# A change to a kernel

A Trainium2 kernel in raw Bass. Each change is traced through the code before it is run; then its result is given, and at the end why.

## The inputs

From the reference program:

~~~python
D_MODEL = 1024
BATCH = 1
SEQ = 512
DEPTH = 1
CHUNK = 64
Q_BLOCK = 128
NORM_EPS = 1e-6
MLA_HEADS = 8
MLA_Q_RANK = 384
MLA_KV_RANK = 256
MLA_NOPE = 64
MLA_ROPE = 32
MLA_QK_DIM = MLA_NOPE + MLA_ROPE
MLA_V = 64
ROPE_THETA = 10000.0
FOX_HEADS = 8
FOX_HEAD_DIM = 64
FOX_WIDTH = FOX_HEADS * FOX_HEAD_DIM
SSM_HEADS = 16
SSM_HEAD_DIM = 64
SSM_INNER = SSM_HEADS * SSM_HEAD_DIM
SSM_GROUPS = 2
SSM_STATE = 128
SSM_CONV = 4
SSM_XBC = SSM_INNER + 2 * SSM_GROUPS * SSM_STATE
D_FF = 2816
FFN_CONV = 3
N_BRANCH = 3
MLA_OUT = MLA_HEADS * MLA_V
MLA_IN = MLA_Q_RANK + MLA_KV_RANK + MLA_ROPE
FOX_IN = 3 * FOX_WIDTH + FOX_HEADS
SSM_IN = SSM_INNER + SSM_XBC + SSM_HEADS
GATE_IN = N_BRANCH * D_MODEL
D_IN = MLA_IN + FOX_IN + SSM_IN + GATE_IN
PLE_DIM = 256
BRANCH_WIDTH = D_MODEL // 2
N_BRANCH_2 = 4
SG_BLOCK = 128
SG_GROUPS = 4
SG_WIDTH = BRANCH_WIDTH
GLA_HEADS = 4
GLA_DK = 64
GLA_DV = BRANCH_WIDTH // GLA_HEADS
GLA_RANK = 16
GLA_TAU = 16.0
ATT_HEADS = 8
ATT_BAND = 9
def setup_inputs(seed=0):
    out = dict(first_inputs(seed))
    for name, value in second_inputs(seed + 1).items():
        if name != "x":
            out[name + "_2"] = value
    return out
def setup_inputs(seed=0):
    import zlib
    import numpy as np
    out = dict(_drawn_inputs(seed))
    spreads = {}
    factors = {'norm_mix_g': 3.041,
     'b_gate': 8.0,
     'mla_q_norm_g': 8.0,
     'mla_kv_norm_g': 8.0,
     'mla_q_gain': 8.0,
     'mla_k_gain': 8.0,
     'fox_q_gain': 8.0,
     'fox_k_gain': 8.0,
     'ssm_conv_b': 22.78,
     'ssm_D': 180.979,
     'ssm_norm_g': 20.242,
     'norm_ffn_g': 3.566,
     'ffn_conv_b': 7.219,
     'sg_ln_g_2': 42.073,
     'sg_ln_b_2': 172.765,
     'gla_b_a_2': 5.881,
     'gla_norm_g_2': 37.459,
     'conv_dw_b_2': 19.132,
     'conv_ln_g_2': 145.233,
     'conv_ln_b_2': 200.0,
     'b_gate_2': 29.6,
     'norm3_g_2': 200.0,
     'b_ple_gate_2': 200.0,
     'norm1_g_2': 2.783,
     'sg_b_2': 29.363,
     'gla_w_a2_2': 3.502,
     'att_rel_bias_2': 24.466,
     'norm2_g_2': 8.0,
     'p_2': 8.0,
     'w_ple_gate_2': 8.0,
     'w_ple_2': 8.0}
    for name, (base, spread) in spreads.items():
        noise = np.random.default_rng([zlib.crc32(name.encode()), seed]).standard_normal(out[name].shape)
        drawn = base * np.exp(spread * noise) if base else spread * noise
        out[name] = __import__('jax').numpy.asarray(drawn.astype(out[name].dtype))
    for name, factor in factors.items():
        out[name] = (out[name] * factor).astype(out[name].dtype)
    return out
~~~

## The kernel

This version passes the check below. Parts that the changes do not touch are left out, as marked.

~~~python
from contextlib import ExitStack
import numpy as np
import concourse.bass as bass
from concourse import mybir
F32 = mybir.dt.float32
F32R = mybir.dt.float32r
I32 = mybir.dt.int32
ALU = mybir.AluOpType
ACT = mybir.ActivationFunctionType
AX = mybir.AxisListType.X
P = 128
EPS = 1e-6
NEG = -1e30
STOP = None
STAGES = ["init", "mla", "ssm", "gates1", "wout1", "ffn1a", "down1a", "ffn1b", "down1b",
          "convin", "band", "sgu", "gla", "gates2", "wout2", "ff2a", "down2a", "ff2b", "down2b", "ple"]
def build(nc, A, out):
    S, DM = A["x"].shape[1:]
    NT = S // P
# ... lines 20 to 24 left out
    HD = 64
    SH = A["ssm_D"].shape[1]
# ... lines 27 to 34 left out
    STEPS = 4 * NT
    PAIR_BANK = 7
    LAG = 3
# ... lines 38 to 42 left out
    first, second = ([(n, *x) for x in branch_order(4)] for n in range(2))
    order = first + second + [(2, *x) for x in branch_order(8)]
# ... lines 45 to 50 left out
    with ExitStack() as ctx:
        def sb(name, shape, dt=F32):
# ... lines 53 to 68 left out
        AREA = 25600
# ... lines 70 to 75 left out
        arena = sb("arena", [P, AREA])
# ... lines 77 to 82 left out
        mask = sb("mask", [P, S])
# ... lines 84 to 130 left out
        def at(off, *shape, area=None):
            n = int(np.prod(shape))
            v = (arena if area is None else area)[:, off:off + n]
            if len(shape) == 1:
                return v
            names = "abcd"[:len(shape)]
            return v.rearrange(f"p ({' '.join(names)}) -> p {' '.join(names)}",
                               **{c: s for c, s in zip(names, shape)})
        def bc(ap, shape):
            return ap.to_broadcast(shape)
        pe_done = sem("pe_done")
# ... lines 142 to 194 left out
        pairs_out = sem("pairs_out")
# ... lines 196 to 230 left out
        conv_scaled = sem("conv_scaled")
        conv_root_ready = sem("conv_root_ready")
        xw_ready = sem("xw_ready")
        xd_ready = sem("xd_ready")
        ssm_rs = sem("ssm_rs")
        ple_gates_ready = sem("ple_gates_ready")
        rel_dram = nc.dram_tensor("rel_dram", [HEADS, 640], F32, kind="Internal").ap()
        col = {}
        place = []
        def param(name, ap, n):
            start = place[-1][1] + place[-1][2] if place else 0
            if start // P != (start + n - 1) // P:
                start = (start // P + 1) * P
            place.append((ap, start, n))
            col[name] = start
        def turned(s):
            return s - s % 2 if s // 2 % NT < 2 else s
# ... lines 248 to 255 stand in the diff
        def by_tile(*places):
            return [v[:, 0:2 * (t + 1) * P] for t, v in enumerate(places)]
        def heads_p():
# ... lines 259 to 272 stand in the diff
        param("b_gate", krows("b_gate"), 3 * KT)
        param("q_g", krows("mla_q_norm_g"), QR // P)
        param("kv_g", krows("mla_kv_norm_g"), KVR // P)
        param("ssm_b", krows("ssm_conv_b"), 12)
        param("ssm_w", A["ssm_conv_w"].rearrange("l t (k p) -> (l t k) p", p=P), 48)
        param("ssm_g", krows("ssm_norm_g"), KT)
        param("ffn_g", krows("norm_ffn_g"), KT)
        param("norm1", krows("norm1_g_2"), KT)
        for j in range(3):
            param(f"ffn_w{j}", A["ffn_conv_w"][:, j, :].rearrange("l (k p) -> (l k) p", p=P), 2 * FT)
        param("ffn_b", krows("ffn_conv_b"), 2 * FT)
        param("gla_g", krows("gla_norm_g_2"), 4)
        param("gla_b", krows("gla_b_a_2"), 2)
        param("dw_b", krows("conv_dw_b_2"), 4)
        param("dw_w", A["conv_dw_w_2"].rearrange("l t (k p) -> (l t k) p", p=P), 31 * 4)
        param("cl_g", krows("conv_ln_g_2"), 4)
        param("cl_b", krows("conv_ln_b_2"), 4)
        param("b_gate2", A["b_gate_2"].rearrange("l n (k p) -> (l n k) p", p=P), 4 * KT)
# ... lines 291 to 318 left out
        def freed(ins, name):
            ins.then_inc(bank_free[HOME[name][0]], 1)
        def taken(eng, name):
            eng.wait_ge(bank_free[HOME[name][0]], HOME[name][1] + 1)
# ... lines 323 to 331 left out
        def _(pe):
            parts = [0]
            def bank(name, counted=True, pinned=None, hold=False):
                if pinned is None:
                    pinned = ring.pop(0)
                    if not hold:
                        ring.append(pinned)
                HOME[name] = (pinned, uses[pinned])
                if counted:
                    DONE[name] = len(DONE) + 1
                slab_of[name] = len(slabs) - 1
                if uses[pinned]:
                    pe.wait_ge(bank_free[pinned], uses[pinned])
                uses[pinned] += 1
                return ps[pinned]
# ... lines 347 to 355 left out
            def product(out_, st, mv, first, last):
                pe.matmul(out_, st[0], mv[0], start=first, stop=False)
                pe.matmul(out_, st[0], mv[1], start=False, stop=False)
                return pe.matmul(out_, st[1], mv[0], start=False, stop=last)
            def gemm_f(name, w, kt, c0, tiles, src, n0=0, between=None):
                for c in range(tiles):
                    b = bank((name, n0 + c))
                    for k in range(kt):
                        sl = slice(c0 + c * P, c0 + (c + 1) * P)
                        mm = product(b[:, :], [x[:, k, sl] for x in w], src(k), k == 0, k == kt - 1)
                    mm.then_inc(pe_done, 1)
                    if between is not None and c == tiles // 2 - 1:
                        between()
            def gemm_t(name, w, kt, c0, n, src, half=0):
                for t in range(NT):
                    b = bank((name, t, half))
                    for k in range(kt):
                        mm = product(b[:, 0:n], src(k, t), [x[:, k, c0:c0 + n] for x in w], k == 0, k == kt - 1)
                    mm.then_inc(pe_done, 1)
            def gemm_t_long(name, full, c0, src, half=0, k0=0, kn=None, between=None):
# ... lines 376 to 378 left out
                for ks in starts:
# ... lines 380 to 383 left out
                    for t in range(NT):
                        if ks == 0:
                            banks.append(bank((name, t, half), counted=False, hold=between is not None))
                        for k in range(kt):
                            mm = product(banks[t][:, :], src(ks + k, t), [x[:, k, :] for x in w],
                                         ks + k == 0, last_slab and k == kt - 1)
                        if last_slab:
                            mm.then_inc(pe_done, 1)
                            DONE[name, t, half] = len(DONE) + 1
                        elif t == NT - 1:
                            mm.then_inc(slab_part, 1)
# ... lines 395 to 419 left out
            def gemm_f_by_halves(name, w, tiles, between=None):
                banks = [bank((name, c), counted=False) for c in range(tiles)]
                for half in range(2):
# ... lines 423 to 427 left out
                    for k in range(KT):
                        normed(k, half)
                        for c in range(tiles):
                            mm = product(banks[c][:, cols], [x[:, k, c * P:(c + 1) * P] for x in w],
                                         [HH[:, k, cols], HL[:, k, cols]], k == 0, k == KT - 1)
                            if half == 1 and k == KT - 1:
                                mm.then_inc(pe_done, 1)
                                DONE[name, c] = len(DONE) + 1
            def pair(off, tiles):
# ... lines 437 to 442 left out
            def norm_half(half):
                tag, n, _ = norm_now
                pe.wait_ge(xn_ready, NT * n + 2 * half + 2)
                for i in range(KT // 2):
                    b = bank((tag, half, i))
# ... lines 448 to 452 left out
            def attention(tags, first, lhs, rhs, v, p, pts, ready, beside_scores=None):
                ring[:] = [b for b in ring if b != PAIR_BANK]
                steps = len(tags) * STEPS
                def turns(step):
                    tag, j, pair, t = step_of(tags, step)
                    for r in (2 * j, 2 * j + 1):
                        if turned(r) == r:
                            b, c = bank((tag, "PT", r)), 0
                        pe.wait_ge(odd_weights_ready if r % 2 else weights_ready, first + step + 1)
                        for kb in range(t + 1):
                            tr = pe.transpose(b[:, (c + kb) * P:(c + kb + 1) * P],
                                              weights(p, r)[:, kb * P:(kb + 1) * P], ident[:, :])
                        c = t + 1
                        if r == 2 * j + 1 or t >= 2:
                            tr.then_inc(pe_done, 1)
                def scores(step):
                    tag, j, pair, t = step_of(tags, step)
                    n = (t + 1) * P
                    if t == 0:
                        ready(tag, pair)
                    for odd in range(2):
                        b = bank((tag, "S", 2 * j + odd))
                        pe.matmul(b[:, 0:n], lhs(tag, 2 * pair + odd, t), rhs(tag, 2 * pair + odd, n),
# ... lines 476 to 515 stand in the diff
                b = bank((tag, which, h))
                for t in range(NT):
                    tr = pe.transpose(b[0:d, t * P:(t + 1) * P], src[:, t, h, 0:d], ident[:, :])
                tr.then_inc(pe_done, 1)
            def turn_heads(tag, which, src, d):
                for h in range(HEADS):
                    turn_head(tag, which, h, src, d)
            after_heads = [None]
            def pe_init():
                pe.wait_ge(consts, 1)
                pe.wait_ge(gain_in, 16)
                pe.transpose(bank("gain")[:, 0:KT], rows[0:KT, 0, :], ident[0:KT, 0:KT]).then_inc(pe_done, 1)
            def pe_mla():
                def first_parameters():
                    pe.wait_ge(first_params_in, 16 * (len(first_params) - 1))
                    pe.transpose(bank(("par", 0))[:, 0:P], rows[:, 0, :], ident[:, :]).then_inc(pe_done, 1)
                def parameters():
                    pe.wait_ge(params_in, 16 * (len(place) - len(first_params)))
                    for j in range(1, NPAR):
                        b = bank(("par", j))
# ... lines 536 to 547 left out
                cg = pair(2048, 5)
                taken(pe, ("c", 2))
                for half in range(2):
# ... lines 551 to 553 left out
                    if half == 0:
                        taken(pe, ("c", 5))
                        b = bank("kr")
# ... lines 557 to 560 left out
                        b = bank("cstat")
                        taken(pe, ("c", 4))
                        pe.wait_ge(square_sums, 2)
                        for j, k in enumerate((0, 3)):
                            for t in range(NT):
                                mm = pe.matmul(b[:, 4 * j + t:4 * j + t + 1], sq[:, k, t * P:(t + 1) * P],
                                               ones[:, 0:1], start=True, stop=True)
                        mm.then_inc(pe_done, 1)
# ... lines 569 to 575 left out
                turn_heads("mla", "QT", at(7168, NT, HEADS, DQ), DQ)
                gemm_t_long("fk", full, 1184, hnt)
                pe.wait_ge(heads_ready, 2)
                turn_heads("mla", "KT", at(10240, NT, HEADS, DQ), DQ)
                pe.wait_ge(f_ready, 1)
                b = bank("FT")
# ... lines 582 to 589 left out
                V = {"mla": at(13312, NT, 512), "fox": at(9280, NT, 512)}
                rows_of = {"mla": DQ, "fox": 66}
                def ready(tag, pair):
                    last = HEADS - 1 if tag == "mla" else 2 * pair + 1
                    taken(pe, (tag, "QT", last))
                    taken(pe, (tag, "KT", last))
                def turn_fox(step):
                    h, keys = divmod(step - NT, 2)
                    if 0 <= h < HEADS:
                        pe.wait_ge(heads_ready, 4)
                        if keys:
                            turn_head("fox", "KT", h, Kf, 66)
                        else:
                            turn_head("fox", "QT", h, Qf, 66)
                after_heads[0] = attention(
                    ("mla", "fox"), 0, lambda tag, h, t: QT[0:rows_of[tag], h, t * P:(t + 1) * P],
                    lambda tag, h, n: KT_[0:rows_of[tag], h, 0:n], lambda tag: V[tag], heads_p(), heads_pt(),
                    ready, turn_fox)
            def pe_ssm():
                acc = at(21512, 3, S)
                full = A["w_in"][0].rearrange("(k p) n -> p k n", p=P)
                def turn_conv(c):
                    pe.wait_ge(act_ready, c + 1)
                    b = bank(("xtok", c))
# ... lines 614 to 617 left out
                SS, EB = at(19456, S), at(25088, NT, P)
                gemm_t_long("z", full, 2216, hnt, 0, between=after_heads[0])
                gemm_t_long("z", full, 2728, hnt, 1)
                b = bank("ss")
# ... lines 622 to 625 left out
                b = bank("cdec")
                for t in range(NT):
                    mm = pe.matmul(b[:, t * SH:(t + 1) * SH], EB[0:SH, t, :], ident[0:SH, 0:SH],
                                   start=True, stop=True)
                mm.then_inc(pe_done, 1)
# ... lines 631 to 644 left out
                def yturn(t):
                    for half in range(2):
                        b = bank(("yT", t, half))
# ... lines 648 to 653 left out
                for t in range(NT):
                    tok = slice(t * P, (t + 1) * P)
                    b = bank(("cb", t))
                    for g in range(2):
                        mm = pe.matmul(b[:, g * P:(g + 1) * P], BC[:, g, tok], BC[:, 2 + g, tok],
                                       start=True, stop=True)
                    mm.then_inc(pe_done, 1)
                    def arow(q):
                        b = bank(("ai", t, q))
# ... lines 663 to 665 left out
                    if t > 0:
                        taken(pe, ("up", t - 1, 1))
                        for g in range(2):
                            b = bank(("yo", t, g))
                            pe.matmul(b[:, :], BC[:, 2 + g, tok], St[:, g * 512:(g + 1) * 512],
                                      start=True, stop=True).then_inc(pe_done, 1)
                    if t < NT - 1:
                        for g in range(2):
                            b = bank(("up", t, g))
# ... lines 675 to 682 left out
                    for q in range(4):
                        if q % 2 == 0:
                            b = bank(("yd", t, q // 2))
                        pe.wait_ge(mix_ready, 4 * t + q + 1)
                        for j in range(4):
                            h = 4 * q + j
                            mm = pe.matmul(b[:, (h % 8) * HD:(h % 8 + 1) * HD], M[:, (4 * t + q) % 3, j, :],
                                           xdt[:, h * HD:(h + 1) * HD], start=True, stop=True)
                        if q % 2 == 1:
                            mm.then_inc(pe_done, 1)
                        else:
                            mm.then_inc(yc_ready, 1)
# ... lines 695 to 739 left out
            def pe_wout(tag, name, need, off):
                mg = pair(off, KT)
# ... lines 742 to 750 left out
            def pe_down(tag, name, k0, kn, need):
                full = A[name][0].rearrange("(k p) n -> p k n", p=P)
                ht = pair(0, kn)
# ... lines 754 to 770 left out
            def pe_band():
# ... lines 772 to 782 left out
                after_heads[0] = attention(
                    ("band",), 2 * STEPS, lambda tag, h, t: QT[part(h), h // 2, t * P:(t + 1) * P],
                    lambda tag, h, n: KT_[part(h), h // 2, 0:n], lambda tag: at(12288, NT, 512), band_p(), band_pt(),
                    lambda tag, pair: taken(pe, ("av", NT - 1, 0)))
            def pe_gla():
# ... lines 788 to 792 left out
                def decays(t):
                    if t == 0:
                        pe.wait_ge(decay_in, 16)
                        taken(pe, ("gasm", 0))
                        for c in range(2):
                            b = bank(("la", c))
# ... lines 799 to 810 left out
                for c in range(2):
                    b = bank(("kd", c))
# ... lines 813 to 817 left out
                def updates(c0):
                    taken(pe, ("kd", 1))
                    taken(pe, ("gv", NT - 1, 0))
                    for c in range(c0, c0 + 4, 2):
                        two = [bank(("upd", c)), bank(("upd", c + 1))]
                        for pair in range(2):
                            for j in range(2):
                                rs = slice(64 * j, 64 * j + 64)
                                mm = pe.matmul(two[j][:, pair * 256:(pair + 1) * 256],
                                               kz[rs, c // 2, j, pair * P:(pair + 1) * P],
                                               v[rs, c // 2, pair * 256:(pair + 1) * 256], start=True, stop=True)
                                if pair == 1:
                                    mm.then_inc(pe_done, 1)
                banks = [bank(("gr", t, 0), counted=False) for t in range(NT)]
                for ks in (0, 4):
                    w = slab(4, 512, full[:, ks:ks + 4, 2048:2560])
                    for t in range(NT):
                        for k in range(4):
                            mm = product(banks[t][:, :], hnt(ks + k, t), [x[:, k, :] for x in w],
                                         ks + k == 0, ks + k == KT - 1)
                        if ks == 4:
                            mm.then_inc(gr_done, 1)
                    if ks == 0:
                        mm.then_inc(slab_part, 1)
# ... lines 842 to 850 left out
                def outputs(t):
                    b = bank(("go", t))
                    taken(pe, ("upd", 2 * t + 1))
                    for h in range(4):
                        for j in range(2):
                            c = 2 * t + j
                            mm = pe.matmul(b[64 * j:64 * j + 64, h * P:(h + 1) * P],
                                           qz[:, h, c * 64:(c + 1) * 64], st[:, c, h // 2, :],
                                           start=True, stop=True)
                    mm.then_inc(pe_done, 1)
                updates(4)
                outputs(0)
                outputs(1)
                gate_slab("G2", 0, "g", 0, 0)
                outputs(2)
                outputs(3)
                gate_slab("G2", 0, "g", 0, 1)
                o = at(22528, NT, 512)
                banks = [bank(("goT", k)) for k in range(4)]
# ... lines 870 to 875 left out
            def pe_sgu():
# ... lines 877 to 879 left out
                b = bank("swT")
# ... lines 881 to 890 left out
                for g in range(4):
                    b = bank(("mx", g))
                    for t in range(NT):
                        mm = pe.matmul(b[:, t * P:(t + 1) * P], v[:, t, g * P:(g + 1) * P], swT[:, g, :],
                                       start=True, stop=True)
                    mm.then_inc(pe_done, 1)
# ... lines 897 to 905 left out
            def column_sums(name, src, nth):
                b = bank(name)
# ... lines 908 to 917 left out
            def pe_ple():
                pt, pin = pair(0, 2), at(24576, NT, 256)
                full = A["w_ple_gate_2"][0].rearrange("(k p) n -> p k n", p=P)
                def beside(t):
                    if t == 1:
                        norm_half(1)
                    if t == 3:
                        pe.wait_ge(ple_in, 16)
                        for k in range(2):
                            b = bank(("pT", k))
# ... lines 928 to 933 left out
                for half in (1, 0):
                    for t in range(NT):
                        b = bank(("pp", t, half))
                        for k in range(2):
                            mm = product(b[:, :], [x[:, k, t * P:(t + 1) * P] for x in pt],
                                         [x[:, k, 512 * half:512 * half + 512] for x in w], k == 0, k == 1)
                        mm.then_inc(pe_done, 1)
                slab_read()
                ws = [slab(4, 512, full[:, 0:4, 512:1024])]
                for t in range(NT):
                    b = bank(("pg", t, 1))
                    for k in range(KT):
                        if t == 0 and k == 4:
                            ws.append(slab(4, 512, full[:, 4:8, 512:1024]))
                        mm = product(b[:, :], hnt(k, t), [x[:, k % 4, :] for x in ws[k // 4]], k == 0, k == KT - 1)
                    mm.then_inc(pe_done, 1)
                slab_read()
            program = {
                "init": lambda: (pe_init(), norm("n1", 0)), "mla": pe_mla,
# ... lines 953 to 1005 left out
                    sp.wait_ge(x_ready, NT + t + 1)
                    sp.dma_start(dst[:, t, :], X[:, t, :]).then_inc(out_done, 16)
                sp.wait_ge(out_done, 16 * NT)
        def boundary(eng, own, k):
            eng.drain().then_inc(own, 1)
            eng.wait_ge(pe_done, stage_done[k])
            for end in (scalar_end, vector_end, gpsimd_end):
                if end is not own:
                    eng.wait_ge(end, k + 1)
        @block.gpsimd
        def _(pool):
            chain = [0]
            def link(ins):
                chain[0] += 1
                ins.then_inc(pool_chain, 1)
                pool.wait_ge(pool_chain, chain[0])
            def chunk_mask():
# ... lines 1023 to 1029 stand in the diff
                                   base=0, pattern=[[-1, P]], channel_multiplier=1).then_inc(mask_ready, 1)
                attention(0, 2 * STEPS, heads_p())
            def pool_init():
                pool.memset(hb[:, 7:8], 1.0).then_inc(one_in, 1)
                pool.memset(rows[:, :, :], 0.0).then_inc(rows_zero, 1)
                pool.dma_start(at(0, 320)[0:HEADS, :], A["att_rel_bias_2"][0]).then_inc(rel_in, 16)
                link(pool.memset(ident[:, :], 0.0))
                link(pool.affine_select(out=ident[:, :], in_=ident[:, :], compare_op=ALU.not_equal, fill=1.0,
                                        base=0, pattern=[[-1, P]], channel_multiplier=1))
                link(pool.memset(ones[:, :], 1.0))
                link(pool.affine_select(out=tri[:, :], in_=ones[:, :], compare_op=ALU.is_ge, fill=0.0,
                                        base=0, pattern=[[1, P]], channel_multiplier=-1))
                chunk_mask()
                pool.memset(hb[:, 6:7], EPS)
                for i in range(ROPE // 2):
                    last = pool.memset(invf[:, i:i + 1], float(np.float32(1.0) / np.float32(
                        np.float32(10000.0) ** (np.float32(2 * i) / np.float32(ROPE)))))
                last.then_inc(consts, 1)
            def pool_ssm():
# ... lines 1049 to 1052 left out
                HQ = [P, SH, HD]
                def hv(ap):
                    return ap.rearrange("p (h d) -> p h d", d=HD)
# ... lines 1056 to 1083 left out
            def attention(first, steps, p):
                for step in range(steps):
                    pool.wait_ge(sums_inverted, first + step + 1)
                    s = 2 * (step % STEPS) + 1
                    pool.tensor_scalar(weights(p, s), weights(p, s), rowinv[:, s:s + 1], None, ALU.mult)\
# ... lines 1089 to 1098 left out
            def pool_convin():
                taken(pool, ("ai", NT - 1, 3))
                link(pool.memset(mask[:, :], 0.0))
                pool.memset(mask[64:P, S - 64:S], -NEG).then_inc(mask_ready, 1)
# ... lines 1103 to 1108 left out
            program = {"init": lambda: (pool_init(), pool_norm1()), "mla": pool_heads, "band": lambda: attention(2 * STEPS, STEPS, band_p()), "ssm": pool_ssm, "ffn1a": pool_ffn1, "gla": pool_gla, "convin": pool_convin}
# ... lines 1110 to 1114 left out
        def _(act):
# ... lines 1116 to 1118 left out
            def split(upto):
                while made[0] < min(upto + 1, len(slabs)):
# ... lines 1121 to 1123 left out
                    act.activation(WH[:, j % RING, 0:n], W[:, j % RING, 0:n], ACT.Copy).then_inc(slab_hi, 1)
                    made[0] += 1
            def split_piece(j, q):
# ... lines 1127 to 1130 left out
                ins = act.activation(WH[:, j % RING, sl], W[:, j % RING, sl], ACT.Copy)
# ... lines 1132 to 1157 left out
            def act_norm(n, gain, tag=None):
                def evict(half):
                    cols = slice(half * S // 2, (half + 1) * S // 2)
                    for k in range(KT):
                        b = use(act, (f"n{n + 1}", half, k // 2))
                        act.activation(HH[:, k, cols], b[:, k % 2 * 256:k % 2 * 256 + 256], ACT.Copy,
# ... lines 1164 to 1183 left out
                for t in range(NT):
                    if t == NT - 1:
                        evict(0)
                    taken(act, (tag, t, 1))
                    square(t, n)
                split(slab_of[tag, 0, 1] + 2)
                evict(1)
            def attention(tags, first, p, pts, beside_scores=None):
                steps = len(tags) * STEPS
                for now in range(steps + LAG):
                    if now < steps:
                        tag, j, pair, t = step_of(tags, now)
                        for s in (2 * j, 2 * j + 1):
                            taken(act, (tag, "S", s))
                            act.activation(weights(p, s), weights(p, s), ACT.Exp, bias=rowneg[:, s:s + 1],
                                           scale=-1.0, accum_out=rowsum[:, s:s + 1]).then_inc(probs_ready, 1)
                    step = now - LAG
# ... lines 1201 to 1210 stand in the diff
                b = use(act, (tag, "QT", h))
                freed(act.activation(dst[0:d, h, :], b[0:d, :], ACT.Copy, scale=gq[0:d, gcol:gcol + 1]), (tag, "QT", h))
            def act_turn(tag, dst, d, gcol):
                for h in range(HEADS):
                    act_turn_head(tag, h, dst, d, gcol)
            def act_mla():
                cg, sq = split_at(2048, 5, S), at(15360, 5, S)
                taken(act, ("par", 0))
                for i in range(5):
                    b = result(("c", i))
                    act.activation(sq[:, i, :], b[:, :], ACT.Square).then_inc(squares_in, 1)
                    act.activation(cg[:, i, :], b[:, :], ACT.Copy,
                                   scale=pcol("q_g", i) if i < 3 else pcol("kv_g", i - 3)).then_inc(hi_ready, 1)
                    if i == 1:
                        split(slab_of["c", 2] + 1)
                        act.wait_ge(cos_arg, 1)
                        act.activation(hb[0:SH, 5:6], hb[0:SH, 2:3], ACT.Exp)
                        act.activation(cosin[:, :, :, :], cosin[:, :, :, :], ACT.Sin).then_inc(cos_done, 1)
                b = result(("c", 5))
                freed(act.activation(at(1024, S)[0:96 + SH, :], b[0:96 + SH, :], ACT.Copy), ("c", 5))
                split(slab_of["c", 5] + 2)
                root(stat[:, 0:8])
                Q, K, V = at(7168, NT, HEADS, DQ), at(10240, NT, HEADS, DQ), at(13312, NT, HEADS, HD)
# ... lines 1234 to 1242 left out
                for half in range(2):
                    for t in range(NT):
# ... lines 1245 to 1247 left out
                        act.activation(K[:, t, hs, 0:NOPE], bv[:, :, 0:NOPE], ACT.Copy, scale=stat[:, 4 + t:5 + t])
                        freed(act.activation(V[:, t, hs, :], bv[:, :, NOPE:P], ACT.Copy, scale=stat[:, 4 + t:5 + t]), ("ukv", t, half))
# ... lines 1250 to 1263 left out
                for t in range(NT):
                    b = result(("fq", t, 0))
                    freed(act.activation(Qa[:, t, :, 0:HD], b[:, :].rearrange("p (h d) -> p h d", h=HEADS), ACT.Copy), ("fq", t, 0))
                split(slab_of["fk", 0, 0])
                act_turn("mla", at(15360, HEADS, S), DQ, 0)
# ... lines 1269 to 1272 left out
                for t in range(NT):
                    b = result(("fk", t, 0))
                    freed(act.activation(Ka[:, t, :, 0:HD], b[:, :].rearrange("p (h d) -> p h d", h=HEADS), ACT.Copy), ("fk", t, 0))
# ... lines 1276 to 1280 left out
                for t in range(NT):
                    b = result(("fv", t, 0))
                    freed(act.activation(V2[:, t, :], b[:, :], ACT.Copy), ("fv", t, 0))
# ... lines 1284 to 1286 left out
                def beside_scores(step):
                    h, keys = divmod(step - NT, 2)
                    if 0 <= h < HEADS and not keys:
                        act_turn_head("fox", h, at(15360, HEADS, S), 66, 2)
                    if 24 <= step < 28:
                        split_piece(slab_of["z", 0, 0], step % 4)
                attention(("mla", "fox"), 0, heads_p(), heads_pt(), beside_scores)
            def fox_squares(T):
                Tv = T.rearrange("p t h d -> p (t h) d")[:, :, 0:HD]
                act.activation(beside(2112, 3 * HEADS, HD), Tv[:, 0:3 * HEADS], ACT.Square)
                act.activation(at(6656, HEADS, HD), Tv[:, 3 * HEADS:], ACT.Square).then_inc(head_squares, 1)
# ... lines 1298 to 1301 left out
            def act_ssm():
# ... lines 1303 to 1325 left out
                for c in range(12):
# ... lines 1327 to 1329 left out
                    freed(act.activation(raw[:, c % 2, 3:3 + S], b[:, :], ACT.Copy), ("xbc", c))
# ... lines 1331 to 1349 left out
                def scale(t):
                    act.wait_ge(ssm_rs, t + 1)
                    act.activation(xt[:, t, :], xt[:, t, :], ACT.Copy, scale=stat[:, t:t + 1]).then_inc(yn_ready, 1)
# ... lines 1353 to 1373 left out
            def rows_high(tag, n):
# ... lines 1375 to 1381 left out
                for k in range(kt):
                    act.activation(in_tiles(ys[:, k, :]), whole_row(tag, n, k), ACT.Copy).then_inc(hi_ready, 1)
            def gate_out(tag, n, kind, cc, j):
# ... lines 1385 to 1399 left out
                for c in cs:
                    split(slab_of[((tag, "b", n, cc), c)] + 1)
                    if n == count - 1:
                        k = 4 * cc + c
                        act.wait_ge(sum_ready, sums + k + 1)
                        act.activation(mg[:, k, :], MG[:, k, :], ACT.Copy).then_inc(hi_ready, 1)
# ... lines 1406 to 1422 left out
            def act_ffn1(i0, i1):
# ... lines 1424 to 1429 left out
                def high(i):
                    act.wait_ge(prod_ready, i + 1)
                    act.activation(hh[:, i - i0, :], p[:, i % 2, :], ACT.Copy).then_inc(hi_ready, 1)
                for i in range(i0, i1 + 2):
                    if i < i1:
                        for c in range(2):
# ... lines 1436 to 1438 left out
                            freed(act.activation(raw[:, i % 2, c, 2:2 + S], b[:, :], ACT.Copy), (("up", i), c))
# ... lines 1440 to 1445 left out
            def act_band():
                QT, KT_, V = at(8192, 4, S), at(10240, 4, S), at(12288, NT, 512)
                for name, dst, sc in (("aq", QT, -HD ** -0.5), ("ak", KT_, 1.0)):
                    for c in range(4):
                        b = result((name, c))
                        src = backwards(b[:, :]) if name == "aq" else in_tiles(b[:, :])
                        freed(act.activation(in_tiles(dst[:, c, :]), src, ACT.Copy, scale=sc), (name, c))
                for t in range(NT):
                    b = result(("av", t, 0))
                    freed(act.activation(V[:, t, :], b[:, :], ACT.Copy), ("av", t, 0))
# ... lines 1456 to 1459 left out
            def act_gla():
                b = result(("gasm", 0))
                freed(act.activation(at(22528, S)[0:16, :], b[0:16, :], ACT.Copy), ("gasm", 0))
# ... lines 1463 to 1473 left out
                for t in range(NT):
                    b = result(("gv", t, 0))
                    freed(act.activation(v[:, t, :], b[:, :], ACT.Copy), ("gv", t, 0))
# ... lines 1477 to 1486 left out
                for c in range(2):
                    b = result(("gqk", 2 + c))
                    freed(act.activation(kd[:, c, :], b[:, :], ACT.Copy), ("gqk", 2 + c))
                act_conv_squares()
                for c in range(2):
                    b = result(("gqk", c))
                    for j in range(2):
                        rs = slice(64 * j, 64 * j + 64)
                        ins = act.activation(qz[rs, 2 * c + j, :], b[rs, :], ACT.Copy, scale=64 ** -0.5)
# ... lines 1496 to 1504 left out
                def squares(t):
                    b = use(act, ("go", t))
                    act.activation(at(10240, NT, 512)[:, t, :], b[:, :], ACT.Square)
                    freed(act.activation(at(22528, NT, 512)[:, t, :], b[:, :], ACT.Copy), ("go", t))
# ... lines 1509 to 1517 left out
                for k in range(4):
                    b = use(act, ("goT", k))
                    freed(act.activation(dst[:, k, :], b[:, :], ACT.Copy, scale=pcol("gla_g", k)), ("goT", k))
# ... lines 1521 to 1569 left out
            def act_ple():
# ... lines 1571 to 1575 left out
                for k in range(2):
                    b = use(act, ("pT", k))
                    act.activation(pt[:, k, :], b[:, :], ACT.Copy).then_inc(hi_ready, 1)
# ... lines 1579 to 1583 left out
                for t in range(NT):
                    b = use(act, ("pp", t, 1))
                    freed(act.activation(pps[:, t, :], b[:, :], ACT.Copy), ("pp", t, 1))
# ... lines 1587 to 1605 left out
            program = {
                "init": lambda: (act_init(), act_norm(0, "mix_g")), "mla": act_mla,
# ... lines 1608 to 1624 left out
        def _(dve):
# ... lines 1626 to 1677 left out
            def dve_tables():
# ... lines 1679 to 1706 left out
                for j, (name, sc) in enumerate((("mla_qg", -DQ ** -0.5), ("mla_kg", 1.0),
                                                ("fox_qg", -HD ** -0.5), ("fox_kg", 1.0))):
# ... lines 1709 to 1711 left out
                link(dve.memset(gq[HD:HD + 2, 2:3], -1.0))
                link(dve.memset(gq[HD:HD + 2, 3:4], 1.0))
# ... lines 1714 to 1768 left out
            def attention(tags, first, p, pts, mask, dst, beside_scores=None):
                steps = len(tags) * STEPS
                def least(step):
                    tag, j, pair, t = step_of(tags, step)
                    n = (t + 1) * P
                    for s in (2 * j, 2 * j + 1):
                        b = use(dve, (tag, "S", s))
                        if step >= 4:
                            was, i = step_of(tags, step - 4)[:2]
                            use(dve, (was, "PT", turned(2 * i + s % 2)))
                        freed(dve.tensor_tensor_reduce(out=weights(p, s), in0=b[:, 0:n],
                                                       in1=mask(tag, 2 * pair + s % 2)[:, S - n:S],
                                                       scale=1.0, scalar=3.0e38, op0=ALU.add, op1=ALU.min,
                                                       accum_out=rowneg[:, s:s + 1]), (tag, "S", s))
                def divide(step):
                    s = 2 * (step % STEPS)
                    dve.wait_ge(probs_ready, 2 * (first + step + 1))
                    dve.reciprocal(rowinv[:, s:s + 2], rowsum[:, s:s + 2]).then_inc(sums_inverted, 1)
                    dve.wait_ge(sums_inverted, first + step + 1)
                    dve.tensor_scalar(weights(p, s), weights(p, s), rowinv[:, s:s + 1], None, ALU.mult)\
                        .then_inc(weights_ready, 1)
                def copy_turned(step):
                    tag, j, pair, t = step_of(tags, step)
# ... lines 1792 to 1802 stand in the diff
                for now in range(steps + LAG + 2):
                    if now < steps:
                        least(now)
                    if 0 <= now - 1 < steps:
                        divide(now - 1)
                    if 0 <= now - LAG < steps:
                        copy_turned(now - LAG)
                    if now >= 2 * NT and now % NT == 0:
                        output(now - NT - 1)
                    if beside_scores is not None:
                        beside_scores(now)
            def head_norm(T, sq, d, col0, nth):
                Tv = T.rearrange("p t h d -> p (t h) d")[:, :, 0:d]
                sv = sq.rearrange("p (a d) -> p a d", d=d)
                st = stat2[:, col0:col0 + 32]
                dve.wait_ge(head_squares, nth)
                link(dve.tensor_reduce(st, sv, AX, ALU.add))
# ... lines 1820 to 1843 left out
            def dve_mla():
# ... lines 1845 to 1891 left out
                split(slab_of["fk", 0, 0])
                dve.wait_ge(soft_ready, 1)
                v, a = at(5632, S)[0:HEADS, :], at(6144, S)[0:HEADS, :]
                link(dve.scalar_tensor_tensor(v, v, 0.0, a, ALU.max, ALU.add))
                dve.tensor_tensor_scan(a, bc(ones[0:HEADS, 0:1], [HEADS, S]), v, 0.0, ALU.mult, ALU.subtract)\
                    .then_inc(f_ready, 1)
                split(slab_of["fk", 0, 0] + 1)
                fox_sums(0, 3)
                fox_scale(Qa, 0)
                dve_turn("mla", at(19456, HEADS, S), DQ, 1)
                b = use(dve, "FT")
                f = b[:, 0:NT * HEADS].rearrange("p (t h) -> p t h", t=NT)
                dve.tensor_copy(Qa[:, :, :, HD], f)
                freed(dve.tensor_scalar(Ka[:, :, :, HD + 1], f, -1.0, None, ALU.mult), "FT")
                dve.memset(Qa[:, :, :, HD + 1], 1.0)
                dve.memset(Ka[:, :, :, HD], 1.0)
                split(slab_of["fv", 0, 0])
                fox_sums(32, 4)
                fox_scale(Ka, 32)
                dve.wait_ge(mask_ready, 2)
                masks = {"mla": mask, "fox": at(11328, S)}
                def beside_scores(step):
                    h, keys = divmod(step - NT, 2)
                    if 0 <= h < HEADS and keys:
                        dve_turn_head("fox", h, at(19456, HEADS, S), 66, 3)
                    if 20 <= step < 24:
                        split_piece(slab_of["z", 0, 0] - 1, step % 4, True)
                    if 25 <= step < 29:
                        split_piece(slab_of["z", 0, 0], (step - 1) % 4)
                attention(("mla", "fox"), 0, heads_p(), heads_pt(), lambda tag, h: masks[tag],
                          {"mla": at(0, 4, S), "fox": at(2048, 4, S)}, beside_scores)
            def fox_sums(col0, nth):
                st = stat2[:, col0:col0 + 32]
                dve.wait_ge(head_squares, nth)
                dve.tensor_reduce(st[:, 0:3 * HEADS], beside(2112, 3 * HEADS, HD), AX, ALU.add).then_inc(head_sums, 1)
                dve.tensor_reduce(st[:, 3 * HEADS:], at(6656, HEADS, HD), AX, ALU.add).then_inc(head_sums, 1)
                dve.wait_ge(head_sums, 2 * (nth - 2))
                roots[0] += 1
                dve.tensor_scalar(st, st, 1.0 / HD, EPS, ALU.mult, ALU.add).then_inc(var_ready, 1)
            def fox_scale(T, col0):
                Tv = T.rearrange("p t h d -> p (t h) d")[:, :, 0:HD]
# ... lines 1933 to 1935 left out
                dve.tensor_tensor(Tv, Tv, bc(st.unsqueeze(2), [P, 32, HD]), ALU.mult).then_inc(heads_ready, 1)
# ... lines 1937 to 1943 left out
            def dve_ssm():
                raw, acc = at(20480, 2, 516), at(21512, 3, S)
                xt, Bt = at(12288, NT, DM), at(18432, NT, 256)
                SS, EB = at(19456, S), at(25088, NT, P)
# ... lines 1948 to 2012 left out
                M, U = at(23552, 3, 4, P), split_at(25088, S)
# ... lines 2014 to 2018 left out
                HQ = [P, SH, HD]
                def hv(ap):
                    return ap.rearrange("p (h d) -> p h d", d=HD)
# ... lines 2022 to 2036 left out
                for t in range(NT):
# ... lines 2038 to 2053 left out
                    if t > 0:
                        for g in range(2):
                            hs = slice(8 * g, 8 * g + 8)
                            b = use(dve, ("yo", t, g))
                            freed(dve.tensor_tensor(hv(xsc[:, :]), hv(b[:, :]),
                                                   bc(TS[:, t, 96 + 8 * g:104 + 8 * g].unsqueeze(2), [P, 8, HD]),
# ... lines 2060 to 2066 left out
                    if t < NT - 1:
                        for g in range(2):
                            sl = slice(g * 512, (g + 1) * 512)
                            b = use(dve, ("up", t, g))
                            if t > 0:
                                taken(dve, ("up", t - 1, g))
                                link(dve.tensor_tensor(hv(St[:, sl]), hv(St[:, sl]),
                                                       bc(CD[:, t * SH + 8 * g:t * SH + 8 * g + 8].unsqueeze(2),
                                                          [P, 8, HD]), ALU.mult))
# ... lines 2076 to 2204 left out
            def dve_gla():
# ... lines 2206 to 2244 left out
                def updates(c0):
                    for c in range(c0, c0 + 4):
# ... lines 2247 to 2249 left out
                        for pair in range(2):
                            for j in range(2):
                                rs = slice(64 * j, 64 * j + 64)
                                u = b[rs, pair * 256 + j * P:pair * 256 + (j + 1) * P]
                                if c == 0:
                                    ins = dve.tensor_copy(st[rs, c, pair, :], u)
                                else:
                                    ins = dve.scalar_tensor_tensor(
                                        st[rs, c, pair, :], st[rs, c - 1, pair, :],
                                        stat2[rs, 8 + 8 * pair + c:9 + 8 * pair + c], u, ALU.mult, ALU.add)
# ... lines 2260 to 2315 left out
            def dve_convin():
                G, glu, bias = at(8192, 4, S), at(GLU, 4, 542), at(BIAS, HEADS, 512)
                dve.wait_ge(pool_zero, 4)
                for c in range(4):
# ... lines 2320 to 2328 left out
                    for h in range(4 * c - 4, 4 * c) if 1 <= c <= 2 else []:
                        ins = dve.scalar_tensor_tensor(bias[:, h, :], bias[:, h, :], -1.0, mask[:, :],
# ... lines 2331 to 2426 left out
            program = {
                "init": lambda: (dve_init(), dve_norm(0, "mix_g")), "mla": dve_mla,
# ... lines 2429 to 2455 left out
    shape = inputs["x"].shape
# ... lines 2457 to 2460 left out
~~~

## The check

Each version is built for the chip and then run in the instruction-level simulator with its race detector on. The run must end, and the outputs must be finite and agree with the reference within bounds. A version can fail by a data race, a semaphore race, a deadlock, NaN or inf, wrong values, a read of memory that it has not written, or a refusal by the build. The simulator fills memory that was never written with NaN and refuses most reads of bytes that still belong to an earlier tile.

## Change 1, to the kernel above

~~~diff
--- before.py
+++ after.py
@@ -248,8 +248,10 @@
         def weights(p, s):
             n = (s // 2 % NT + 1) * P
             return p[s // 2 % NT][:, s % 2 * n:s % 2 * n + n]
-        def turned_weights(pts, s):
-            return weights(pts, s)
+        def turned_tiles(pts, t):
+            return pts[:, :, 0:t + 1, P * t:P * t + P] if t < 3 else pts[:, :, 1:5, 0:P]
+        def turned_row(pts, odd, kb):
+            return pts[:, odd].rearrange("p k c -> p (k c)")[:, 4 * P * kb:3 * P * kb + 4 * P]
         def step_of(tags, step):
             j = step % STEPS
             return tags[step // STEPS], j, j // NT, j % NT
@@ -259,14 +261,13 @@
             q = beside(2112, 1536)
             return by_tile(q[:, 0:256], q[:, 256:768], q[:, 768:1536], at(4608, 1024))
         def heads_pt():
-            a, b = at(11840, 768), at(23552, 1792)
-            return by_tile(a[:, 0:256], a[:, 256:768], b[:, 0:768], b[:, 768:1792])
+            v = arena[:, 1152:25600].rearrange("p (o x) -> p o x", o=2)
+            return v[:, :, 10176:12096].rearrange("p o (k c) -> p o k c", c=3 * P)
         def band_p():
             q = at(18432, 2560)
             return by_tile(q[:, 0:256], q[:, 256:768], q[:, 768:1536], q[:, 1536:2560])
         def band_pt():
-            q = at(0, 2560)
-            return by_tile(q[:, 0:256], q[:, 256:768], q[:, 768:1536], q[:, 1536:2560])
+            return at(0, 2, 5, 3 * P)
         def krows(name):
             return A[name].rearrange("l (k p) -> (l k) p", p=P)
         param("mix_g", krows("norm_mix_g"), KT)
@@ -476,40 +477,30 @@
                                   start=True, stop=True).then_inc(pe_done, 1)
                 def outputs(step):
                     tag, j, pair, t = step_of(tags, step)
-                    if t == 0:
-                        outs[0] = bank((tag, "O", pair), counted=False, pinned=PAIR_BANK)
-                    o = outs[0]
-                    taken(pe, (tag, "PT", turned(2 * j + 1)))
-                    if t >= 2:
-                        taken(pe, (tag, "PT", 2 * j))
-                    for kb in range(t + 1):
+                    o = bank((tag, "O", pair), counted=False, pinned=PAIR_BANK)
+                    for r in range(2 * (j - t), 2 * j + 2):
+                        taken(pe, (tag, "PT", turned(r)))
+                    for kb in range(NT):
                         for odd in range(2):
                             h = 2 * pair + odd
-                            mm = pe.matmul(o[HD * odd:HD * odd + HD, t * P:(t + 1) * P],
-                                           v(tag)[:, kb, h * HD:(h + 1) * HD],
-                                           turned_weights(pts, 2 * j + odd)[:, kb * P:(kb + 1) * P],
-                                           start=(kb == 0), stop=(kb == t))
+                            mm = pe.matmul(o[HD * odd:HD * odd + HD, kb * P:NT * P], v(tag)[:, kb, h * HD:(h + 1) * HD],
+                                           turned_row(pts, odd, kb), start=(kb == 0), stop=(kb == NT - 1))
                     mm.then_inc(pairs_out, 1)
-                outs = [None]
                 for step in range(steps):
                     scores(step)
+                    if step >= NT and step % NT == NT - 1:
+                        outputs(step - NT)
                     if step >= LAG:
                         turns(step - LAG)
-                    if step >= LAG + 2 and step % 2 == 1:
-                        outputs(step - LAG - 2)
-                        outputs(step - LAG - 1)
                     if beside_scores is not None:
                         beside_scores(step)
                 turns(steps - LAG)
                 def last_steps(t):
                     if t == 0:
                         turns(steps - 2)
-                        outputs(steps - 4)
-                        outputs(steps - 3)
                     if t == 1:
                         turns(steps - 1)
                     if t == 2:
-                        outputs(steps - 2)
                         outputs(steps - 1)
                 return last_steps
             def turn_head(tag, which, h, src, d):
@@ -1023,7 +1014,7 @@
                 link(pool.memset(mask[:, :], 0.0))
                 pool.memset(mask[0:64, S - 64:S], -NEG).then_inc(mask_ready, 1)
             def pool_heads():
-                causal = at(11328, S)
+                causal = at(4096, S)
                 use(pool, ("mla", "KT", HEADS - 1))
                 link(pool.memset(causal, 0.0))
                 pool.affine_select(out=causal[:, S - P:S], in_=causal[:, S - P:S], compare_op=ALU.is_ge, fill=-NEG,
@@ -1201,10 +1192,12 @@
                     tag, j, pair, t = step_of(tags, step)
                     if step >= 0 and t >= 2:
                         if step >= 4:
-                            act.wait_ge(pairs_out, first + step - 3)
+                            act.wait_ge(pairs_out, (first + step) // NT)
                         for r in (2 * j, 2 * j + 1):
                             b = use(act, (tag, "PT", r))
-                            freed(act.activation(turned_weights(pts, r), b[:, 0:(t + 1) * P], ACT.Copy), (tag, "PT", r))
+                            freed(act.activation(turned_tiles(pts, t)[:, r % 2],
+                                                 b[:, 0:(t + 1) * P].rearrange("p (k c) -> p k c", c=P), ACT.Copy),
+                                  (tag, "PT", r))
                     if beside_scores is not None:
                         beside_scores(now)
             def act_turn_head(tag, h, dst, d, gcol):
@@ -1792,11 +1785,12 @@
                     if t < 2:
                         b = use(dve, (tag, "PT", 2 * j))
                         if step >= 4:
-                            dve.wait_ge(pairs_out, first + step - 3)
-                        freed(dve.tensor_copy(pts[t], b[:, 0:2 * (t + 1) * P]), (tag, "PT", 2 * j))
+                            dve.wait_ge(pairs_out, (first + step) // NT)
+                        freed(dve.tensor_copy(turned_tiles(pts, t), b[:, 0:2 * (t + 1) * P].rearrange(
+                            "p (o k c) -> p o k c", o=2, c=P)), (tag, "PT", 2 * j))
                 def output(step):
                     tag, j, pair, t = step_of(tags, step)
-                    dve.wait_ge(pairs_out, first + step + 1)
+                    dve.wait_ge(pairs_out, (first + step) // NT + 1)
                     b = ps[HOME[tag, "O", pair][0]]
                     src = backwards(b[:, :]) if tag == "band" else in_tiles(b[:, :])
                     freed(dve.tensor_copy(in_tiles(dst[tag][:, pair, :]), src), (tag, "O", pair))
~~~

### Trace

1. Hunks in order.
- `turned_weights` gives way to `turned_tiles(pts, t)` (write view) and `turned_row(pts, odd, kb)` (read view).
- `heads_pt` becomes a [P, 2, 5, 384] view of `arena`.
- `band_pt` becomes `at(0, 2, 5, 384)`.
- PE `outputs`: one call per head pair, bank 7, four `kb` times two `odd` matmuls, one `pairs_out` increment per pair; new call point in the step loop; `last_steps` loses three calls.
- `pool_heads`: `causal` moves from 11328 to 4096.
- ACT and DVE copies of the PT banks use `turned_tiles`; waits on `pairs_out` are divided by NT.
- DVE `output` waits `(first + step) // NT + 1`.

2. Constants: S = 512, NT = 4, STEPS = 16, LAG = 3. `steps` is 32 for mla and fox, 16 for band with `first` = 32.

3. Addresses of `heads_pt`, in elements. `arena[:, 1152:25600]` is 24448 long, so each half is 12224. Half 0 covers 1152 + 10176 = 11328 to 13248; half 1 covers 13376 + 10176 = 23552 to 25472. Each is 1920 = 5 x 384, inside AREA. Fox V `at(9280, NT, 512)` ends at 11328 and mla V starts at 13312; KT ends at 19456 + 4096 = 23552. No overlap with these. The old fox mask, 11328 to 11840, now lies in half 0.

4. Write against read within one half, flat offsets. For t < 3, block kb goes to 384 kb + 128 t. For t = 3, `pts[:, :, 1:5, 0:P]` puts block kb at 384 (kb + 1). `turned_row` reads 512 kb to 384 kb + 512.
- kb 0: 0 to 512, holding t0, t1, t2 at 0, 128, 256 and t3 at 384.
- kb 1: 512 to 896, holding t1 at 512, t2 at 640, t3 at 768.
- kb 2: 1024 to 1280, holding t2 at 1024, t3 at 1152.
- kb 3: 1536 to 1664, holding t3.
Widths 512, 384, 256, 128 match the output `kb * P:NT * P`. The ten blocks are distinct, and each one read is written by steps t = 0..3 of the pair.

5. Operands. The DVE copy is [P, 2, t+1, 128] on both sides, one PSUM input; the order `(o k c)` matches `turns`, which puts the odd head at column block c = t + 1. The ACT copy is [P, t+1, 128]. The step between halves is 12224 elements, inside one partition row and below the 32768 at which the Trainium skill, page "SBUF — State Buffer", says code generation fails. The widest matmul writes 512 fp32, one bank.

6. Can one `start` clear another group's bits? The Trainium skill, page "PSUM — Partial Sum Buffer", states that a first matmul clears the bank only on the quadrants it writes. odd 0 writes partitions 0 to 63, odd 1 writes 64 to 127. Each kb 0 matmul has `start` and covers all 512 columns; kb 1..3 add onto set bits. The sums are right.

7. PE call points. `step % 4 == 3 and step >= 4` gives steps 7, 11, ..., 31, calling `outputs(3)`, `outputs(7)`, ..., `outputs(27)`; `last_steps(2)` adds `outputs(31)`. Eight increments; band adds four (steps 7, 11, 15 and the last), total 12. At step 7 PE has issued `turns(0..3)` in steps 3..6. `outputs(3)` has j = 3, t = 3 and takes r = 0..7, turned to 0, 0, 2, 2, 4, 5, 6, 7, all present in `HOME` and all freed by a copy.

8. Overwrite of `pts`. `copy_turned(4)` waits `pairs_out` >= 4 // 4 = 1, which is `outputs(3)`. Step 18 on ACT waits 4, which is `outputs(15)`; step 31 waits 7, `outputs(27)`. Band step 4 waits 36 // 4 = 9, its first call. DVE `output(3)` at now = 8 waits 3 // 4 + 1 = 1; `output(31)` at now = 36 waits 8. Every count names the call that read the bytes or produced the bank.

9. Is there a cycle? PE order at step 7: `scores(7)`, `outputs(3)`, `turns(4)`. `outputs(3)` needs ACT's copy of step 3, at ACT now = 6, and DVE's copies at now 3 and 4. ACT now = 6 first needs `least(6)`, which needs `turns(2)` of PE step 5. All come earlier. DVE now = 7 runs `least(7)`, `divide(6)`, then `copy_turned(4)`, which needs `turns(4)`, issued right after `outputs(3)` and needing step 4's weights and a ring bank, freed by `least(6)`. Bank 7 for `outputs(7)` at PE step 11 needs `output(3)` at DVE now = 8, behind `least(8)` and `copy_turned(5)` from PE step 8. Ring banks: `scores(7)` reuses banks of steps 6 and earlier, freed by now = 6. No cycle on the printed lines; the caller of `last_steps` is left out.

10. Who reads the mask? `pool_heads` now writes `causal = at(4096, S)`. The diff has no hunk at the reader: `masks = {"mla": mask, "fox": at(11328, S)}` in `dve_mla` stays. No printed line reads 4096 as a mask and none writes a mask at 11328. From `least(16)` on, `in1=mask(...)[:, S - n:S]` reads arena 11840 - n to 11840, which is flat 512 - n to 512 of half 0 of `pts`. For t = 0 that is flat 384 to 512, the t3 block of kb 0; for t = 3 it is flat 0 to 512.

11. Are those reads ordered with the writes? They were written by step 3's copy at the latest, so they are finite probabilities, not NaN. `least(16)` at DVE now = 16 reads flat 384 to 512. Earlier ACT write: t = 3 of step 11, ACT now = 14. DVE `copy_turned(12)` at now = 15 waits `pairs_out` >= 3, `outputs(11)`, which took that copy; ordered. Later ACT write: step 15, at ACT now = 18, after `taken(act, (tag, "S", s))` of step 18, freed by `least(18)`. So it follows `least(18)`, but `least(19)` reads flat 0 to 512.

12. `least(19)` waits for `scores(19)` and `use(dve, PT)` of step 15. Those wait for PE's transposes; whether `scores(19)` covers ACT's copy depends on the ring. Calls run S, S, PT(s) over seven banks: `scores(19)` reuses banks given seven calls earlier, before `turns(15)` at PE step 18. `outputs(15)`, which takes the copy, is issued after `scores(19)`. Only the odd head's S bank differs, and it also precedes PT 6 and 7 of step 15. ACT's write of flat 384 to 512 for r = 2j at now = 18 and DVE's read in `least(19)` have no semaphore between them: an unordered write and read by two engines. The body of `use` is left out; it is used as the wait for PE's result.

13. A further pair: `least(17)` reads flat 256 to 512 while ACT's copy of step 14 (t = 2, flat 256 to 384) runs at ACT now = 17, after `taken` on S of step 17, freed by `least(17)`; ordered. On DVE itself `copy_turned(16)` at now = 19 writes flat 0 to 128 and `least(20)` reads 384 to 512 only.

14. The new `causal` write, 4096 to 4608, lies between the fox output (ends 4096) and `heads_p` at 4608, after `use(pool, ("mla", "KT", HEADS - 1))`. `cg = pair(2048, 5)` covered it, with its PE readers ahead of those transposes. Other users are left out.

15. Weighing. The fox scores get probabilities in place of a causal mask, so values are wrong on every schedule, but that shows only at the final comparison. The missing order of step 12 is in the semaphore graph itself and arises mid-run, at fox step 19, so the race detector should report it first. Forecast: a data race on arena 11712 to 11840; wrong values otherwise.

Verdict before the run: it fails with a data race (chance of passing: 3 in 100).

### Result

The version failed with a data race.

~~~text
RaceCondition: Single-core race (core 0)
READ(arena) without proper synchronization with prior op WRITE(arena) which is Activation instruction #167, but this READ is only synchronized with Activation instructions through #163.
Prior Instruction I-11533 : ACT Activation wait:S[pe_done]>=137 out=[dt.float32@arena_set+11584:[[25600, 128], [384, 3], [1, 128]]] in=[dt.float32@ps2_set:[[512, 128], [1, 384]], 0, 1, 0] func=ActivationFunctionType.Copy  update:S[bank_free2]++1
Current Instruction I-13846 : DVE TENSOR_TENSOR_REDUCE_ADD_MIN wait:S[pe_done]>=137 out=[dt.float32@X_set+2880:[[4096, 128], [1, 384]], dt.float32@rowneg_set+4:[[32, 128], [1, 1]]] in=[dt.float32@ps5_set:[[512, 128], [1, 384]], dt.float32@arena_set+11456:[[25600, 128], [1, 384]], 300000000000000000000000000000000000000, 1] isa_opcode=174 verify=True op_name=TENSOR_TENSOR_REDUCE_ADD_MIN rd1_en=True subdim=0 shape=CustomDveShape.TTSS imm2=0.0 row=1 perf_max=0 stateful=False 
~~~

## Trying a fix

Step 10 found the stale reader and step 12 its race. The DVE read arena 11456 to 11840 is the old fox mask with t = 2; ACT's write at 11584 is `turned_tiles`, t = 2. The run stops one tile width earlier. `masks` must follow `causal` to 4096.

~~~diff
--- before.py
+++ after.py
@@ -1904,5 +1904,5 @@
                 fox_scale(Ka, 32)
                 dve.wait_ge(mask_ready, 2)
-                masks = {"mla": mask, "fox": at(11328, S)}
+                masks = {"mla": mask, "fox": at(4096, S)}
                 def beside_scores(step):
                     h, keys = divmod(step - NT, 2)
~~~

The fox scores then read the mask that `pool_heads` writes, behind the wait on `mask_ready`, and nothing reads `pts` as a mask. The range 4096 to 4608 lies between the fox output and the last tile of `heads_p`. The risks are a left-out user of that range and the larger `band_pt`, which now ends at 3840 instead of 2560 and which the run may not have reached. Neither shows a conflict in the printed lines, so a pass is more likely. Chance of passing: 80 in 100.

The patched version passed the check.

The run confirms that the stale reader was the fault, and that the larger `band_pt` and the range 4096 to 4608 pass the simulator; the patched version was not run on a chip. The patch cures the fault, adds no wait and keeps the whole change. "step 12 its race" is false: step 12 pairs step 15's copy with `least(19)`, while `rowneg_set+4` is s = 4, the read of `least(18)`.

## Why change 1 failed

The rule is the message's: a read must be ordered after another engine's write. A wait for PE's transposes does not cover ACT's copy of them. The Trainium skill, page "Trainium Architecture — The Big Picture", agrees that engines synchronize only through semaphores.

Before the change Pool wrote the mask ahead of `dve.wait_ge(mask_ready, 2)`, and `pts` began at 11840. By the code a chip would be harmed too, adding probabilities in place of the causal mask (not run).

The trace in hindsight. Step 10 decided it: the mask reader stayed at 11328, inside `pts`. The trace named a later pair.

Step 15, "at fox step 19 ... arena 11712 to 11840": the reported read is `least(18)`, overlapping the write at 11584 to 11712. Step 13 tested step 14's copy against `least(17)` only.

Step 12, "Calls run S, S, PT(s)": `turn_fox` adds one bank call in steps 4 to 19. "PT 6 and 7 of step 15": r is 30 and 31. No run tested its pair at step 19 by itself.

Steps 9, 12 and 14 rested on left-out lines. The passing run of the patched version settles the doubts of 9 and 14 for the simulator. The wrong values that step 15 forecast come from the same line, which the patched version repairs.

To carry over. When a buffer addressed by a literal offset moves, search for the old number in every engine's program. If a stale reader lands in a buffer rewritten inside a pipelined loop, test each write against the next read of those bytes on every trip.
